# A change to a kernel

A Trainium2 kernel in raw Bass. Each change is traced through the code before it is run; then its result is given, and at the end why.

## The inputs

From the reference program:

~~~python
D_MODEL = 2048
BATCH = 1
SEQ = 512
DEPTH = 1
DEC_BATCH = 8
DEC_SEQ = 1
PAST_LEN = 2048
PAGE_SIZE = 128
MIX_DIM = D_MODEL
CONV_DIM = MIX_DIM // 4
CONV_W = 3
HG_DIM = MIX_DIM // 4
HG_HEADS = 4
HG_DK = HG_DIM // HG_HEADS
HG_CHUNK = 16
HEAD_DIM = 64
ATTN_DIM = MIX_DIM - CONV_DIM - HG_DIM
N_HEADS = ATTN_DIM // HEAD_DIM
N_KV_HEADS = N_HEADS // 4
Q_PER_KV = N_HEADS // N_KV_HEADS
KV_DIM = N_KV_HEADS * HEAD_DIM
WINDOW = 128
N_GROUPS = 4
EXPERTS_PER_GROUP = 4
N_EXPERTS = N_GROUPS * EXPERTS_PER_GROUP
TOP_K = 2
D_EXPERT = D_MODEL // 4
ALPHA = (2 * DEPTH) ** 0.25
BETA = (8 * DEPTH) ** -0.25
LN_EPS = 1e-5
RMS_EPS = 1e-6
SPLIT_SIZES = (CONV_DIM, CONV_DIM, CONV_DIM, HG_DIM, HG_DIM, HG_DIM, HG_DIM, ATTN_DIM, KV_DIM, KV_DIM)
IN_DIM = sum(SPLIT_SIZES)
kernel_name = "hymba_hybrid_conv_hgrn2_swa_hmoe_step"
F32 = jnp.float32
_drawn_inputs = setup_inputs
def setup_inputs(seed: int = 0) -> dict:
    key = jax.random.key(seed)
    ks = jax.random.split(key, 24)
    nrm = lambda k, shape, scale: jax.random.normal(k, shape, F32) * scale
    w_buf = min(WINDOW, PAST_LEN)
    return {
        "x_prompt": nrm(ks[0], (BATCH, SEQ, D_MODEL), 1.0),
        "x_sample": nrm(ks[1], (DEC_BATCH, DEC_SEQ, D_MODEL), 1.0),
        "state_conv": nrm(ks[2], (DEPTH, DEC_BATCH, CONV_W - 1, CONV_DIM), 1.0),
        "state_hgrn": nrm(ks[3], (DEPTH, DEC_BATCH, HG_HEADS, HG_DK, HG_DK), 0.5),
        "cache_k_win": nrm(ks[4], (DEPTH, DEC_BATCH, w_buf, N_KV_HEADS, HEAD_DIM), 1.0),
        "cache_v_win": nrm(ks[5], (DEPTH, DEC_BATCH, w_buf, N_KV_HEADS, HEAD_DIM), 1.0),
        "w_in": nrm(ks[6], (DEPTH, D_MODEL, IN_DIM), D_MODEL ** -0.5),
        "w_out": nrm(ks[7], (DEPTH, MIX_DIM, D_MODEL), BETA * MIX_DIM ** -0.5),
        "conv_w": nrm(ks[8], (DEPTH, CONV_W, CONV_DIM), CONV_W ** -0.5),
        "hg_lb_param": nrm(ks[9], (DEPTH, HG_DIM), 1.0),
        "hg_gain": 1.0 + nrm(ks[10], (DEPTH, HG_DK), 0.02),
        "attn_sinks": nrm(ks[11], (DEPTH, N_HEADS), 1.0),
        "ln1_g": 1.0 + nrm(ks[12], (DEPTH, D_MODEL), 0.02),
        "ln1_b": nrm(ks[13], (DEPTH, D_MODEL), 0.02),
        "w_group": nrm(ks[14], (DEPTH, D_MODEL, N_GROUPS), D_MODEL ** -0.5),
        "b_group": nrm(ks[15], (DEPTH, N_GROUPS), 0.01),
        "w_router": nrm(ks[16], (DEPTH, D_MODEL, N_EXPERTS), D_MODEL ** -0.5),
        "b_router": nrm(ks[17], (DEPTH, N_EXPERTS), 0.01),
        "w_gate": nrm(ks[18], (DEPTH, N_EXPERTS, D_MODEL, D_EXPERT), D_MODEL ** -0.5),
        "w_up": nrm(ks[19], (DEPTH, N_EXPERTS, D_MODEL, D_EXPERT), D_MODEL ** -0.5),
        "w_down": nrm(ks[20], (DEPTH, N_EXPERTS, D_EXPERT, D_MODEL), BETA * D_EXPERT ** -0.5),
        "ln2_g": 1.0 + nrm(ks[21], (DEPTH, D_MODEL), 0.02),
        "ln2_b": nrm(ks[22], (DEPTH, D_MODEL), 0.02),
    }
def setup_inputs(seed=0):
    import zlib
    import numpy as np
    out = dict(_drawn_inputs(seed))
    spreads = {}
    factors = {'hg_gain': 21.57,
     'b_group': 168.698,
     'b_router': 27.406,
     'ln2_g': 20.894,
     'ln2_b': 21.545,
     'attn_sinks': 9.04}
    for name, (base, spread) in spreads.items():
        noise = np.random.default_rng([zlib.crc32(name.encode()), seed]).standard_normal(out[name].shape)
        drawn = base * np.exp(spread * noise) if base else spread * noise
        out[name] = __import__('jax').numpy.asarray(drawn.astype(out[name].dtype))
    for name, factor in factors.items():
        out[name] = (out[name] * factor).astype(out[name].dtype)
    return out
~~~

## The kernel

This version passes the check below. Parts that the changes do not touch are left out, as marked.

~~~python
import math
from contextlib import ExitStack
import numpy as np
import concourse.bass as bass
from concourse import mybir
F32 = mybir.dt.float32
F32R = mybir.dt.float32r
F16 = mybir.dt.float16
I32 = mybir.dt.int32
ALU = mybir.AluOpType
ACT = mybir.ActivationFunctionType
AX = mybir.AxisListType
D = 2048
# ... lines 14 to 16 left out
NT, TT = 5, T // 5
KC = D // 128
# ... lines 19 to 86 left out
def build(nc, a, o):
    MIX = schedule()
    x1_rows = nc.dram_tensor("x1_rows", [T, D], F32, kind="Internal").ap()
    p_rows = nc.dram_tensor("p_rows", [T, D], F32, kind="Internal").ap()
    y_rows = nc.dram_tensor("y_rows", [T, D], F32, kind="Internal").ap()
    base = (nc.sbuf_base + 63) // 64 * 64
    def sb(name, shape, dt, off):
        return nc.alloc_sbuf_tensor_at(name, shape, dt, offset=base + off)
# ... lines 95 to 100 left out
    O_RING = 7168
    RAW = sb("RAW", [128, 2, 2048], F32, O_RING)
    HI = sb("HI", [128, 2, 2048], F32R, O_RING + 16384)
    LO = sb("LO", [128, 2, 2048], F32R, O_RING + 32768)
    O_XT = O_RING + 49152
# ... lines 106 to 112 left out
    EARLY_HL = sb("EARLY_HL", [128, 16, T], F32R, O_PR)
    EARLY_AT = [(12, 13), (14, 15), (0, 1)]
    SC = sb("SC", [128, 4, 256], F32, O_T)
    PT = sb("PT", [128, 2, 4, 128], F32, O_T + 4096)
    VT = sb("VT", [128, 4, 128], F32, O_T + 8192)
    KCA = sb("KCA", [128, DB, 128], F32, O_T + 10240)
    VCA = sb("VCA", [128, DB, 128], F32, O_T + 14336)
    SELF = sb("SELF", [DB, 2, 128], F32, O_T + 18432)
    KTS = sb("KTS", [128, DB, 128], F32, O_T)
    SST = sb("SST", [128, 64], F32, O_T + 19456)
    SSR = sb("SSR", [64, 128], F32, O_T + 19712)
    PST = sb("PST", [128, 64], F32, O_T + 20224)
    PF = sb("PF", [128, SEQ], F32, O_T)
    SF = sb("SF", [128, SEQ], F32, O_T + 2048)
    AT = sb("AT", [128, 4, 128], F32, O_T + 4096)
    TMP = sb("TMP", [128, T], F32, O_T + 6144)
    VTK = sb("VTK", [128, 4, 128], F32, O_T + 8256)
    EF = sb("EF", [128, 2, T], F32, O_T + 10304)
    QF = sb("QF", [128, 2, T], F32, O_T + 14464)
    S0 = sb("S0", [128, DB, 128], F32, O_T + 18624)
    CVO = sb("CVO", [128, 4, 18], F32, O_T + 22720)
    R = sb("R", [TT, NT, D], F32, O_PR)
    NRT = 8
    RT = sb("RT", [128, NRT, T], F32, O_Y)
    LG = sb("LG", [TT, D], F32, O_Y + NRT * T * 4)
    GB5 = sb("GB5", [5, D], F32R, O_Y + NRT * T * 4 + 8192)
    RAW5 = R[0:5, 0:4, 1536:2048]
    WR = sb("WR", [128, KC, 20], F32, 2048)
    GB1 = sb("GB1", [128, 2, KC], F32, 2048 + KC * 80)
    GW = sb("GW", [128, KC, 20], F32, 2048 + KC * 88)
    O_RT = O_PR + 40960
    rt = [O_RT]
    def small(name, shape, dt=F32):
        n = int(np.prod(shape[1:])) * 4
        off = rt[0]
        rt[0] += (n + 31) // 32 * 32
        return sb(name, shape, dt, off)
    NRAW, NHL = 6, 3
# ... lines 151 to 156 stand in the diff
    XGF = sb("XGF", [128, KC, 128], F32, O_M + 8192)
    XGL = sb("XGL", [128, KC, 128], F32R, O_M + 16384)
    YO = sb("YO", [128, D], F32, O_M + 24576)
    H = sb("H", [128, 512], F32, O_M + 32768)
    SG = sb("SG", [128, 512], F32, O_M + 34816)
# ... lines 162 to 170 stand in the diff
    X8, Q8 = (sb(n, [128, 2, 64], F32, O_8 + 512 * k) for k, n in enumerate(("X8", "Q8")))
    LG8, LB8 = (sb(n, [128, 64], F32, O_8 + 2048 + 256 * k) for k, n in enumerate(("LG8", "LB8")))
    ROWS = sb("ROWS", [128, 128], F32, O_8 + 2560)
    BANK = nc.alloc_psum_tensor("BANK", [128, 8, 512], F32)
    SINK = SM[:, 0:16]
    GAIN = SM[:, 16:17]
    LBP = SM[:, 20:24]
    LB0 = SM[:, 24:28]
    OML = SM[:, 28:32]
    LBT = SM[:, 32:36]
    EPS_LN = SM[:, 36:37]
    EPS_RMS = SM[:, 37:38]
    SINKC = SM[:, 38:40]
    CW = SM[:, 40:52]
    HIST = SM[:, 64:128].rearrange("p (j b r) -> p j b r", j=4, b=DB)
    MX = SM[:, 128:144].rearrange("p (k j) -> p k j", j=4)
    MXS = SM[:, 144:150]
    DEC = SM[:, 152:156]
    FS = [SM[:, 160:168], SM[:, 168:176]]
    ST = SM[:, 176:326].rearrange("p (i n s) -> p i n s", i=NT, n=5)
    EPS_LN2 = SM[:, 52:53]
    MV2 = SM[:, 348:364].rearrange("p (i s) -> p i s", i=NF)
    S8 = SM[:, 368:376]
    SEL5, SGN5 = SM[0:5, 53:54], SM[0:5, 54:55]
    MV = SM[:, 328:348].rearrange("p (i s) -> p i s", i=NT)
    with ExitStack() as ctx:
        def sem(name):
            return ctx.enter_context(nc.semaphore(name))
        s_const = sem("const_in")
        s_ones = sem("ones_set")
        s_x = [sem(f"x_in{g}") for g in range(8)]
        s_xh = sem("x_hi")
        s_xl = sem("x_lo")
        s_raw = [sem(f"weights_in{s}") for s in range(2)]
        s_hi = sem("weights_hi")
        s_lo = sem("weights_lo")
        s_w0 = [sem(f"first_weights_in{k}") for k in range(4)]
        s_acc = sem("proj_ready")
# ... lines 209 to 223 left out
        s_self = sem("self_rows_in")
        s_w_kv = sem("kv_states_out")
        s_m = [sem(f"sample_{n}") for n in ("kt", "kt_copied", "scores", "scores_copied", "turned", "max", "exp", "probs", "pt", "pt_copied", "out")]
        h_clamp = sem("hg_clamped")
        h_e = sem("hg_exp")
        h_f = sem("hg_f")
        h_g = sem("hg_logf")
        h_fac = sem("hg_factors_exp")
        h_mul = sem("hg_factors_ready")
        h_k = sem("hg_k_ready")
        h_gc = sem("hg_gate_clamped")
        h_ge = sem("hg_gate_exp")
        h_upd = sem("hg_sums_updated")
        h_lev = sem("hg_level_ready")
        h_acc = sem("hg_level_added")
        h_vt = sem("hg_v_turned")
        h_vtc = sem("hg_v_copied")
        h_fin = sem("hg_final_exp")
        h_ks = sem("hg_k_to_end")
        h_kt = sem("hg_k_turned")
        h_ktc = sem("hg_k_copied")
        h_u = sem("hg_u_ready")
        h_st = sem("hg_states_ready")
        h_s0 = sem("hg_state_in")
        h_vb = sem("hg_v_spread")
        h_sn = sem("hg_sample_states")
        h_o = sem("hg_out_ready")
        h_sq = sem("hg_squares")
        h_ss = sem("hg_square_sums")
        h_rt = sem("hg_root")
        h_out = sem("hg_states_out")
        c_out = sem("conv_states_out")
        s_yh = sem("mix_hi")
        s_yl = sem("mix_lo")
        s_ym = sem("mix_early_moved")
        s_r = [sem(f"residual_in{k}") for k in range(NRT)]
        s_ob = sem("out_ready")
        s_rt = sem("out_added")
        s_turn = sem("residual_turned")
# ... lines 263 to 269 stand in the diff
        s_c5 = sem("ln1_shift_ready")
        s_t5 = sem("ln1_shift_turned")
        s_l5 = sem("ln1_shift_copied")
        s_q = sem("ln1_shift_product")
        s_x1 = sem("x1_ready")
        s_x1w = sem("x1_out")
        s_log = sem("logits_ready")
        s_rc = sem("route_consts")
        r_e = sem("route_exp_in")
        r_x = sem("route_exp")
        r_hot = sem("route_hot")
        r_rank = sem("route_rank")
        r_tab = sem("route_onehots")
        r_tabm = sem("route_table")
        r_tix = sem("route_tokens")
        r_idx = sem("route_indices")
        b_raw = [sem(f"expert_in{s}") for s in range(NRAW)]
        b_hi = sem("expert_hi")
        b_lo = [sem(f"expert_lo{s}") for s in range(NHL)]
        b_used = sem("expert_used")
        b_xg = sem("tokens_in")
        b_tx = sem("tokens_turned")
        b_ix = sem("gather_indices")
        b_iy = sem("scatter_indices")
        b_xh = sem("tokens_hi")
        b_xl = sem("tokens_lo")
        b_sg = sem("silu_ready")
        b_h = sem("h_ready")
        b_th = sem("h_turned")
        b_hh = sem("h_hi")
        b_hl = sem("h_lo")
        b_y = sem("down_copied")
        b_yw = sem("block_out")
        s_passed = sem("waits_passed")
        s_y0 = sem("y_rows_set")
        f_in = [sem(f"y_in{i}") for i in range(NF)]
        f_in8 = sem("y_in_samples")
        f_ln = sem("ln2_in")
# ... lines 308 to 331 left out
        HOT = small("HOT", [TT, 2, NT, 16])
        PM = small("PM", [TT, 2, NT, 16])
        GM, GS, DIF, V1, V2, TMIN = (small(n, [TT, NT]) for n in ("GM", "GS", "DIF", "V1", "V2", "TMIN"))
        CT = small("CT", [TT, 16, NT])
        PX = [small(f"PX{k}", [TT, 24]) for k in range(2)]
        POS = small("POS", [TT, 2, NT])
        NBK = small("NBK", [TT, 2 * NT])
        GE = small("GE", [TT, 2 * NT, MAXB + 2])
        ONE = small("ONE", [TT, 2 * NT, MAXB + 1])
        NB1 = MAXB + 1
        OH = sb("OH", [TT, 2, NT, 128], F32R, O_M + 24576)
        TB = sb("TB", [TT, 2 * NT, 4 * NB1 + 4], F32R, O_M + 24576 + 5120)
        TABF = small("TABF", [128, NB1])
        TIX = small("TIX", [128, MAXB + 1], I32)
        YIX = small("YIX", [128, MAXB + 1], I32)
        TIXC = small("TIXC", [128, 1], I32)
        YIXC = small("YIXC", [128, 1], I32)
        EBC = small("EBC", [TT, MAXB + 1, 16])
        EBF = small("EBF", [TT, 32])
        EBI = small("EBI", [1, 32], I32)
        C5 = sb("C5", [TT, NT, 5], F32R, rt[0])
        L5 = sb("L5", [5, T], F32R, rt[0] + 128)
        L50 = sb("L50", [5, 128], F32R, rt[0] + 2208)
        S5 = sb("S5", [128, 5], F32R, rt[0] + 2720)
        RS4 = sb("RS4", [TT, NT, 4], F32R, rt[0] + 2752)
        VALR = sb("VALR", [TT, 2 * NT, 4], F32R, rt[0] + 2848)
        GWS = sb("GWS", [128, 2, 20], F32, rt[0] + 3008)
        RS0 = sb("RS0", [128, 1], F32, rt[0] + 3168)
        TRIR = sb("TRIR", [TT, 2, TT], F32R, rt[0] + 3200)
        def used(eng, u):
            if u < NU:
                eng.wait_ge(s_acc, 2 * u + 2)
            else:
                eng.wait_ge(s_ob, 2 * (u - NU) + 2)
        block = ctx.enter_context(nc.Block())
        def acc(m):
            return BANK[:, m % 3, 0:HALF]
        MB = [BANK[:, 3 + k, :] for k in range(5)]
# ... lines 370 to 375 stand in the diff
            eng.sem_inc(s_passed, 1)
        @block.sync
        def _(sp):
            def unit(u, w):
                if u == 2:
                    sp.wait_ge(s_acc, 2)
                elif u > 2:
                    sp.wait_ge(s_lo, u - 2)
                if u == 3:
                    sp.wait_ge(s_acc, 3)
                sp.dma_start(RAW[:, u % 2, :], w).then_inc(s_raw[u % 2], 16)
            xr = a["xT"].rearrange("p (g n) -> p g n", g=8)
            for k in range(4):
                sp.dma_start(RAW[:, 0, 512 * k:512 * k + 512], a["w_in"][0, :, 512 * k:512 * k + 512]).then_inc(s_w0[k], 16)
                for g in (2 * k, 2 * k + 1):
                    sp.dma_start(Y[:, 2 * g:2 * g + 2, :], xr[:, g, :]).then_inc(s_x[g], 16)
            unit(1, a["w_in"][1])
            unit(2, a["w_in"][2])
            for t, s in ((IDENT, "ident"), (NDIST, "ndist"), (MASK, "mask")):
                sp.dma_start(t[:], a[s]).then_inc(s_const, 16)
            sp.dma_start(NDS[:, :, 1:128], a["nds"][:, :, 0:127]).then_inc(s_const, 16)
            for t, s in ((SINK, "sink"), (SINKC[0:64, :], "sinkc"), (GAIN, "gain"), (LBP, "lbp"), (CW, "cw"), (SM[:, 64:128], "hist")):
                sp.dma_start(t, a[s]).then_inc(s_const, 16)
            kc = a["cache_k"].rearrange("b s n -> s b n")
            vc = a["cache_v"].rearrange("b s n -> s b n")
            def caches(t):
                if t:
                    sp.wait_ge(s_grp, t)
                    sp.wait_ge(s_w_kv, 128 * t)
                for dst, src in ((KCA, kc), (VCA, vc)):
                    sp.dma_start(dst[:, :, :], src[:, :, 128 * t:128 * t + 128]).then_inc(s_kc, 16)
            def att_setup(t):
                sp.wait_ge(s_vt, 2 * t + 2)
                sp.wait_ge(s_kc, 32 * (t + 1))
                sp.dma_start(KCA[0:1, :, :], SELF[:, 0, :]).then_inc(s_self, 16)
                sp.dma_start(VCA[0:1, :, :], SELF[:, 1, :]).then_inc(s_self, 16)
                k_slot = slot(ATT0[t])
                sp.dma_start(o["kp"][t], k_slot[:, SEQ - WIN:SEQ]).then_inc(s_w_kv, 16)
# ... lines 414 to 425 left out
            def hg3(h):
                sp.wait_ge(h_st, h + 1)
                sp.dma_start(o["hp"][h], SF[:, 384:512]).then_inc(h_out, 16)
                sp.wait_ge(h_sn, 2 * h + 2)
                sp.dma_start(o["hs"][h], S0[:, :, :]).then_inc(h_out, 16)
            for q in range(NQ):
                if q % 4 == 0 and 3 <= q // 4 + 2 < NU:
                    unit(q // 4 + 2, a["w_in"][q // 4 + 2])
                if q == 5:
                    caches(0)
                elif q == 62:
                    caches(1)
                for what, n in MIX[q]:
                    if what == "att_setup":
                        pass
                    elif what == "att_turn" and n % 8 == 1:
                        att_setup(n // 8)
                    elif what == "smp0":
                        smp0(n)
                    elif what == "hg_k":
                        if n == 0:
                            sp.wait_ge(s_grp, 2)
                            sp.wait_ge(s_w_kv, 256)
                        hg_states(n)
                    elif what == "hg3":
                        hg3(n)
            for k in range(2):
                unit(NU + k, a["w_out"][k])
            sp.wait_ge(s_grp, 10)
            sp.wait_ge(h_out, 128)
            sp.dma_start(o["cs"], CVO[:, :, :]).then_inc(c_out, 16)
            sp.wait_ge(c_out, 16)
            def residual(m):
                if m < NRT:
                    sp.wait_ge(s_yl, m + 1)
                else:
                    sp.wait_ge(s_log, (m - NRT) // 4 + 1)
                sp.dma_start(RT[:, m % NRT, :], a["xT"][:, T * m:T * m + T]).then_inc(s_r[m % NRT], 16)
# ... lines 464 to 475 stand in the diff
                sp.dma_start(RAWB[:, s, :], w).then_inc(b_raw[s], 16)
            p_out = p_rows.rearrange("(i p) d -> p i d", p=TT)
            for n in range(KC):
                if n + 2 < KC:
                    unit(NU + n + 2, a["w_out"][n + 2])
                if n + 4 < KC:
                    residual(n + 4)
                if n in (6, 10, 14):
                    sp.wait_ge(s_rcp, NT * (n // 4))
                    c0 = 512 * (n // 4 - 1)
                    sp.dma_start(p_out[:, :, c0:c0 + 512], R[:, :, c0:c0 + 512]).then_inc(s_x1w, 16)
                if n == 0:
                    sp.wait_ge(s_yl, KC)
                    sp.dma_start(WR[:, :, :], a["wr"]).then_inc(s_wr, 16)
                    sp.dma_start(GB1[:, :, :], a["gb1"]).then_inc(s_wr, 16)
                    sp.dma_start(LG[:, :], a["ln1g"]).then_inc(s_lg, 16)
                    for t, s in ((TRI, "tri"), (IOS, "ios"), (THB, "thb"), (IO24, "io24"), (IO4, "io4"), (IO16, "io16"), (CUTS, "cuts"), (VAL, "val"), (LIM, "lim"), (RB, "rb")):
                        sp.dma_start(t[:], a[s]).then_inc(s_rc, 16)
                if n == 2:
                    sp.wait_ge(s_ob, 2)
                    sp.wait_ge(s_ym, 2 * EARLY)
                    sp.dma_start(R[0:3, 0:4, 1536:2048], a["ln1g"][0:3, :].rearrange("r (q n) -> r q n", q=4)).then_inc(s_lg, 16)
                    sp.dma_start(R[3:5, 0:4, 1536:2048], a["ln1b"][0:2, :].rearrange("r (q n) -> r q n", q=4)).then_inc(s_lg, 16)
            sp.wait_ge(s_lo, NU + 15)
            for i in range(NRAW):
                if i == 2:
                    sp.wait_ge(s_rcp, 4 * NT)
                    sp.dma_start(p_out[:, :, 1536:1920], R[:, :, 1536:1920]).then_inc(s_x1w, 16)
                    sp.wait_ge(s_ob, 2 * KC)
# ... lines 505 to 510 stand in the diff
                sp.wait_ge(s_x1, q if q <= EARLY_X1 else q + 4)
                sp.dma_start(x1_rows[i * TT:(i + 1) * TT, :], R[:, i, :]).then_inc(s_x1w, 16)
            sp.wait_ge(r_idx, 1)
# ... lines 514 to 530 stand in the diff
                e = sp.value_load(EBI[0:1, bass.ds(j - 1, 1)], min_val=0, max_val=NE - 1)
# ... lines 532 to 538 stand in the diff
            gate_up(1, 0)
            down(1, 8)
            with sp.Fori(2, MAXB) as j:
                with sp.If(j < nb):
                    gate_up(j, 0)
                    down(j, 8)
            down(nb, 0)
            sp.wait_ge(b_lo[2], 4 * nb)
            passed(sp)
            for t, w in ((LG2, "ln2g"), (LB2, "ln2b")):
                sp.dma_start(t[0:64, :], a[w][0:64, :]).then_inc(f_ln, 16)
                sp.dma_start(t[64:128, :], a[w][0:64, :]).then_inc(f_ln, 16)
            for t, w in ((LG8, "ln2g"), (LB8, "ln2b")):
                sp.dma_start(t[:, :], a[w][0:4, :].rearrange("r (c n) -> (r c) n", c=32)).then_inc(f_ln, 16)
            sp.wait_ge(b_used, 12 * nb)
            passed(sp)
            sp.wait_ge(b_yw, 16 * nb + 16)
            passed(sp)
            for i in range(NF):
                sp.dma_start(X2[:, i, :], y_rows[128 * i:128 * i + 128, :]).then_inc(f_in[i], 16)
                if i == 0:
                    sp.dma_start(X8[:, :, :], y_rows[SEQ:T, :].rearrange("(g r) (c n) -> (r c) g n", g=2, c=32)).then_inc(f_in8, 16)
            sp.wait_ge(f_y8, 1)
            sp.dma_start(o["ys"].rearrange("(g r) (c n) -> (r c) g n", g=2, c=32), Q8[:, :, :]).then_inc(f_out, 16)
            for i in range(NF):
                sp.wait_ge(f_y, i + 1)
                sp.dma_start(o["yp"][128 * i:128 * i + 128, :], YA[:, i, :]).then_inc(f_out, 16)
            sp.wait_ge(f_out, 16 * (NF + 1))
            sp.wait_ge(s_w_kv, 256)
            sp.wait_ge(h_out, 128)
            sp.wait_ge(c_out, 16)
        @block.gpsimd
        def _(pool):
            def lo(u):
                pool.wait_ge(s_hi, u + 1)
                pool.tensor_tensor(LO[:, u % 2, :], RAW[:, u % 2, :], HI[:, u % 2, :].bitcast(F32), ALU.subtract).then_inc(s_lo, 1)
            pool.memset(ONES[:, :], 1.0).then_inc(s_ones, 1)
            pool.wait_ge(s_lo, NU + 1)
            for u in range(NU + 2, NU + 16):
# ... lines 578 to 626 left out
        def _(act):
# ... lines 628 to 632 left out
            def hi(u):
# ... lines 634 to 636 left out
                act.activation(HI[:, u % 2, :], RAW[:, u % 2, :], ACT.Copy).then_inc(s_hi, 1)
# ... lines 638 to 754 left out
                        hg_prep(n)
                    elif what == "hg_factor":
                        hg_factor(n)
                    elif what == "hg_final":
                        hg_final(n)
                    elif what in ("hg1", "hg3", "hg5"):
                        hg(int(what[2:]), n)
                    elif what == "early":
                        act.wait_ge(s_grp, 7)
                        for c in range(EARLY):
                            act.activation(EARLY_HL[:, EARLY_AT[c][0], :], Y[:, c, :], ACT.Copy).then_inc(s_yh, 1)
            copy_proj(2 * NU - 1)
            act.wait_ge(s_acc, 2 * NU)
            for k, c in enumerate(CHUNKS):
                if c in (11, 14, 15):
                    act.wait_ge(s_grp, {11: 8, 14: 9, 15: 10}[c])
                if k >= EARLY:
                    act.activation(XH[:, c, :], Y[:, c, :], ACT.Copy).then_inc(s_yh, 1)
                if k == 8:
                    hi(NU + 1)
            act.wait_ge(s_yl, EARLY)
            for c in range(EARLY):
                for k, dst in enumerate((XH, XL)):
                    act.activation(dst[:, c, :], EARLY_HL[:, EARLY_AT[c][k], :].bitcast(F32), ACT.Copy).then_inc(s_ym, 1)
            act.wait_ge(h_out, 128)
            for n in range(KC):
                if 1 <= n < KC - 1:
                    hi(NU + n + 1)
                if n == 4:
                    act.wait_ge(s_lg, 48)
                    act.activation(GB5[:, :].rearrange("p (q n) -> p q n", q=4), RAW5, ACT.Copy).then_inc(s_hi5, 1)
            act.wait_ge(s_var, 1)
            act.activation(MV[0:TT, :, 2:3], MV[0:TT, :, 1:2], ACT.Sqrt, bias=EPS_LN[0:TT, :]).then_inc(s_sd, 1)
            act.wait_ge(r_e, 1)
            act.activation(G4[1][:, :, :], G4[1][:, :, :], ACT.Exp).then_inc(r_x, 1)
            act.wait_ge(r_e, 2)
            act.activation(DIF[:, :], DIF[:, :], ACT.Exp).then_inc(r_x, 1)
            act.wait_ge(s_t5, 1)
            act.activation(L5[:, 0:4 * TT], BANK[0:5, 7, 0:4 * TT], ACT.Copy).then_inc(s_l5, 1)
# ... lines 794 to 801 stand in the diff
            act.sem_inc(b_hi, 8)
            act.wait_ge(s_t5, 3)
            act.activation(L50[:, :], BANK[0:5, 3, 0:128], ACT.Copy).then_inc(s_l5, 1)
            act.wait_ge(r_idx, 1)
            nb = act.value_load(EBI[0:1, 31:32], min_val=8, max_val=MAXB - 1) + 1
            def silu(j):
                act.wait_ge(b_used, 12 * j + 4 if not isinstance(j, int) else 8)
                act.activation(SG[:, :], BANK[:, 0, :], ACT.Silu).then_inc(b_sg, 1)
            def token_hi(g, j):
                act.wait_ge(b_tx, 4 * j + g + 1)
                act.activation(XGH[:, 4 * g:4 * g + 4, :], BANK[:, 2 + g % 2, :].rearrange("p (c n) -> p c n", c=4), ACT.Copy).then_inc(b_xh, 1)
            def h_hi(j):
                act.wait_ge(b_th, j + 1)
                act.activation(HTH[:, :, :], BANK[:, 6, :].rearrange("p (c n) -> p c n", c=4), ACT.Copy).then_inc(b_hh, 1)
            def out_copy(n, i, j):
                act.wait_ge(b_used, 12 * j - 3 + i)
                act.activation(YO[:, 512 * n:512 * n + 512], BANK[:, 4 + n % 2, :], ACT.Copy).then_inc(b_y, 1)
            act.sem_inc(b_y, 2)
            for g in range(4):
                act.wait_ge(b_tx, g + 1)
                act.activation(XGF[:, 4 * g:4 * g + 4, :], BANK[:, 2 + g % 2, :].rearrange("p (c n) -> p c n", c=4), ACT.Copy).then_inc(b_xh, 1)
            for i in range(2):
                bhi(i, 0, 1)
            silu(0)
            for g in range(4):
                token_hi(g, 1)
            with act.Fori(1, MAXB) as j:
                with act.If(j < nb):
                    h_hi(j - 1)
                    for i in range(2, 10):
                        bhi(i, 0, j)
                    silu(j)
                    token_hi(0, j + 1)
                    bhi(10, 0, j)
                    act.wait_ge(b_yw, 16 * j)
                    out_copy(0, 8, j)
                    token_hi(1, j + 1)
                    bhi(11, 0, j)
                    out_copy(1, 9, j)
# ... lines 841 to 853 left out
            def samples_sd():
                act.wait_ge(f_t8, 2)
                act.activation(S8[:, 4:6], BANK[:, 7, 2:4], ACT.Sqrt, bias=EPS_LN2, scale=1.0 / D).then_inc(f_v8, 1)
            for i in range(NF):
                act.wait_ge(f_in[i], 16)
                act.activation(YB[:, i, :], X2[:, i, :], ACT.Copy, scale=-1.0 / D, accum_out=MV2[:, i, 0:1]).then_inc(f_mu, 1)
                act.wait_ge(f_mu, i + 1)
                done(act.activation(YB[:, i, :], X2[:, i, :], ACT.Square, bias=MV2[:, i, 0:1], accum_out=MV2[:, i, 1:2]))
                act.activation(MV2[:, i, 2:3], MV2[:, i, 1:2], ACT.Sqrt, bias=EPS_LN2, scale=1.0 / D).then_inc(f_sd, 1)
# ... lines 863 to 865 left out
        def _(dve):
# ... lines 867 to 878 left out
            def lo(u):
                dve.wait_ge(s_hi, u + 1)
                dve.tensor_tensor(LO[:, u % 2, :], RAW[:, u % 2, :], HI[:, u % 2, :].bitcast(F32), ALU.subtract).then_inc(s_lo, 1)
# ... lines 882 to 1100 left out
            for n in range(KC):
# ... lines 1102 to 1115 left out
                if n == 0:
                    dve.wait_ge(s_wr, 32)
# ... lines 1118 to 1215 left out
            gate = VAL[:, :, :, 1:2].rearrange("p c i k -> p (c i) k")
            done(dve.tensor_copy(VALR[:, :, 1:2], gate))
            done(tt(VALR[:, :, 2:3], gate, VALR[:, :, 1:2].bitcast(F32), ALU.subtract))
            tt(TB[:, :, 0:4 * NB1].rearrange("p x (k j) -> p x k j", k=4), ONE[:, :, :].unsqueeze(2).to_broadcast([TT, 2 * NT, 4, NB1]),
               VALR[:, :, :].bitcast(F32).unsqueeze(3).to_broadcast([TT, 2 * NT, 4, NB1]), ALU.mult)
            tt(TB[:, :, 4 * NB1:4 * NB1 + 4].rearrange("p (c i) k -> p c i k", c=2), ONE[:, :, 0:1].rearrange("p (c i) k -> p c i k", c=2).to_broadcast([TT, 2, NT, 4]),
               RS4[:, :, :].bitcast(F32).unsqueeze(1).to_broadcast([TT, 2, NT, 4]), ALU.mult)
            tt(OH[:, :, :, :].rearrange("p c i n -> p (c i) n"), bc(SLOT[:, :].unsqueeze(1), TT, 2 * NT, 128), bc(pos.unsqueeze(2), TT, 2 * NT, 128),
               ALU.is_equal).then_inc(r_tab, 1)
            def x1_quarter(q):
                i, c0 = q // 4, 512 * (q % 4)
                dve.wait_ge(s_q, q + 1 if q < 2 else q + 5)
                dve.scalar_tensor_tensor(R[:, i, c0:c0 + 512], R[:, i, c0:c0 + 512], MV[0:TT, i, 2:3], BANK[0:TT, q_bank(q), :], ALU.mult, ALU.add).then_inc(s_x1, 1)
            def first_tokens(g):
                x = XG[:, :].rearrange("p (a k) -> p k a", k=KC)[:, 4 * g:4 * g + 4, :]
                dve.wait_ge(s_q, 2 + g + 1)
                dve.scalar_tensor_tensor(x, x, RS0[:, 0:1], BANK[:, Q0_BANK[g], :].rearrange("p (k a) -> p k a", k=4), ALU.mult, ALU.add).then_inc(s_x1, 1)
            dve.wait_ge(r_tabm, 1)
            tab = BANK[:, 2, 0:4 * NB1].rearrange("p (k j) -> p k j", k=4)
            own = BANK[:, 2, 4 * NB1:4 * NB1 + 4]
            ts(TIXC[:, :], tab[:, 0, 0:1], ROW_SKIP, LIM[:, 0:1], ALU.add, ALU.min).then_inc(r_tix, 1)
            dve.tensor_copy(S5[:, 0:2], own[:, 2:4])
            dve.tensor_copy(S5[:, 2:3], own[:, 2:3]).then_inc(s_c5, 1)
            dve.tensor_copy(RS0[:, :], own[:, 0:1])
            ts(TIX[:, :], tab[:, 0, :], ROW_SKIP, LIM[:, 0:1], ALU.add, ALU.min)
            ts(YIX[:, :], tab[:, 0, :], ROW_SKIP, None, ALU.add)
            done(dve.tensor_copy(TABF[:, :], tab[:, 1, :]))
            done(tt(RS0[:, :], RS0[:, :], own[:, 1:2], ALU.add))
            done(tt(TABF[:, :], TABF[:, :], tab[:, 2, :], ALU.add))
            done(tt(EBC[:, :, :], bc(bstart.unsqueeze(1), TT, MAXB + 1, 16), bc(IO24[:, :].unsqueeze(2), TT, MAXB + 1, 16), ALU.is_le))
            done(dve.tensor_reduce(EBF[:, 0:MAXB + 1], EBC[:, :, :], AX.X, ALU.add))
            ts(EBF[:, 31:32], PX[0][:, 23:24], -1.0, None, ALU.add)
            done(ts(EBF[:, 0:MAXB + 1], EBF[:, 0:MAXB + 1], -1.0, None, ALU.add))
            done(dve.tensor_copy(EBI[:, :], EBF[0:1, :]))
            dve.sem_inc(r_idx, 1)
            dve.wait_ge(s_x1w, 16 * 5)
            for q in range(EARLY_X1):
                x1_quarter(q)
# ... lines 1254 to 1260 stand in the diff
                dve.wait_ge(b_sg, j + 1)
                if not isinstance(j, int) or j >= 1:
                    dve.wait_ge(b_th, j)
                dve.scalar_tensor_tensor(H[:, :], SG[:, :], TABF[:, bass.ds(j, 1)], BANK[:, 1, :], ALU.mult, ALU.mult).then_inc(b_h, 1)
            def token_lo(g, j):
                dve.wait_ge(b_xh, 4 * j + g + 1)
                dve.tensor_tensor(XGL[:, 4 * g:4 * g + 4, :], BANK[:, 2 + g % 2, :].rearrange("p (c n) -> p c n", c=4),
                                  XGH[:, 4 * g:4 * g + 4, :].bitcast(F32), ALU.subtract).then_inc(b_xl, 1)
            def h_lo(j):
                dve.wait_ge(b_hh, j + 1)
                dve.tensor_tensor(HTL[:, :, :], BANK[:, 6, :].rearrange("p (c n) -> p c n", c=4), HTH[:, :, :].bitcast(F32),
                                  ALU.subtract).then_inc(b_hl, 1)
            for s, n in enumerate((3, 3, 2)):
                dve.sem_inc(b_lo[s], n)
            dve.sem_inc(b_xl, 4)
            dve.wait_ge(b_yw, 16)
            for g in range(4):
                first_tokens(g)
            for q in range(EARLY_X1, 4 * NT):
                x1_quarter(q)
            for i in range(2):
                blo(i, 0, 1)
            h_made(0)
            for g in range(4):
                token_lo(g, 1)
            with dve.Fori(1, MAXB) as j:
                with dve.If(j < nb):
                    h_lo(j - 1)
                    for i in range(2, 10):
                        blo(i, 0, j)
                    h_made(j)
                    token_lo(0, j + 1)
                    blo(10, 0, j)
                    token_lo(1, j + 1)
                    blo(11, 0, j)
                    token_lo(2, j + 1)
                    blo(0, 0, j + 1)
                    token_lo(3, j + 1)
# ... lines 1299 to 1305 left out
            def samples_centre():
                dve.wait_ge(f_t8, 1)
                done(ts(S8[:, 0:2], BANK[:, 7, 0:2], -1.0 / D, None, ALU.mult))
# ... lines 1309 to 1317 left out
            def centred(i):
                dve.wait_ge(f_mu, i + 1)
                dve.scalar_tensor_tensor(YA[:, i, :], X2[:, i, :], MV2[:, i, 0:1], LG2[:, :], ALU.add, ALU.mult)
            def finished(i):
                dve.wait_ge(f_sd, i + 1)
                done(dve.reciprocal(MV2[:, i, 2:3], MV2[:, i, 2:3]))
                dve.scalar_tensor_tensor(YA[:, i, :], YA[:, i, :], MV2[:, i, 2:3], LB2[:, :], ALU.mult, ALU.add).then_inc(f_y, 1)
# ... lines 1325 to 1328 left out
            for i in range(NF):
# ... lines 1330 to 1332 left out
                if i + 1 < NF:
                    centred(i + 1)
        @block.tensor
        def _(pe):
# ... lines 1337 to 1352 left out
            def unsplit(u, hf, c):
                w = RAW[:, u % 2, :].rearrange("p (c n) -> p c n", c=KC)
# ... lines 1355 to 1619 left out
            pe.transpose(BANK[0:5, 3, 0:128], S5[:, :].bitcast(F32), IDENT[:, :]).then_inc(s_t5, 1)
            pe.wait_ge(s_l5, 3)
            for g in range(4):
                own = GB5[:, :].rearrange("r (a k) -> r k a", k=KC)[:, 4 * g:4 * g + 4, :]
                pe.matmul(BANK[:, Q0_BANK[g], :], L50[:, :], own, start=True, stop=True).then_inc(s_q, 1)
            for q in range(2, EARLY_X1):
                shift_quarter(q)
            pe.wait_ge(r_idx, 1)
            nb = pe.value_load(EBI[0:1, 31:32], min_val=8, max_val=MAXB - 1) + 1
            def tokens(g, j):
                if isinstance(j, int) and j == 0:
                    pe.wait_ge(s_x1, EARLY_X1 + g + 1)
                    if g >= 2:
                        pe.wait_ge(b_xh, g - 1)
                elif g == 0:
                    pe.wait_ge(b_xg, 16 * j)
                if not isinstance(j, int) or j >= 1:
                    pe.wait_ge(b_xl, 4 * j + g - 1)
                for c in range(4):
                    ins = pe.transpose(BANK[:, 2 + g % 2, 128 * c:128 * c + 128], XG[:, 4 * g + c:D:KC], IDENT[:, :])
                ins.then_inc(b_tx, 1)
            def ready(i, m0, j):
                s = (2 + i) % NHL
                pe.wait_ge(b_lo[s], (8 + i) // NHL + 1 + 4 * (j - 1))
                return HIB[:, s, :].rearrange("p (c n) -> p c n", c=4), LOB[:, s, :].rearrange("p (c n) -> p c n", c=4)
            def gate_up(j, m0):
                pe.wait_ge(b_xl, 4 * j + 4)
                pe.wait_ge(b_h, j)
                for i in range(8):
                    hw, lw = ready(i, m0, j)
                    b = BANK[:, i % 2, :]
                    for c in range(4):
                        cc = 4 * (i // 2) + c
                        pe.matmul(b, XGH[:, cc, :], hw[:, c, :], start=(cc == 0), stop=False)
                        pe.matmul(b, XGL[:, cc, :], hw[:, c, :], start=False, stop=False)
                        ins = pe.matmul(b, XGH[:, cc, :], lw[:, c, :], start=False, stop=(cc == KC - 1))
                    ins.then_inc(b_used, 1)
            def first_gate_up():
# ... lines 1658 to 1665 stand in the diff
                        if c == 3:
                            ins.then_inc(b_used, 1)
                        if q < 4 * NT:
                            shift_quarter(q)
                            shift_quarter(q + 1)
                            q += 2
            def turn_h(j):
                pe.wait_ge(b_h, j + 1)
                if not isinstance(j, int):
                    pe.wait_ge(b_hl, j)
                for c in range(4):
                    ins = pe.transpose(BANK[:, 6, 128 * c:128 * c + 128], H[:, c:512:4], IDENT[:, :])
                ins.then_inc(b_th, 1)
            def down(n, i, j):
                if n == 0:
                    pe.wait_ge(b_hl, j)
                pe.wait_ge(b_y, 4 * (j - 1) + n + 1)
                hw, lw = ready(i, 0, j)
                b = BANK[:, 4 + n % 2, :]
                for c in range(4):
                    pe.matmul(b, HTH[:, c, :], hw[:, c, :], start=(c == 0), stop=False)
                    pe.matmul(b, HTL[:, c, :], hw[:, c, :], start=False, stop=False)
                    ins = pe.matmul(b, HTH[:, c, :], lw[:, c, :], start=False, stop=(c == 3))
                ins.then_inc(b_used, 1)
            for g in range(4):
                tokens(g, 0)
            first_gate_up()
            for g in range(4):
                tokens(g, 1)
            turn_h(0)
            with pe.Fori(1, MAXB) as j:
                with pe.If(j < nb):
                    gate_up(j, 0)
                    for n in range(4):
                        tokens(n, j + 1)
                        down(n, 8 + n, j)
                    turn_h(j)
            for n in range(4):
# ... lines 1704 to 1708 left out
def kernel(x_prompt, x_sample, state_conv, state_hgrn, cache_k_win, cache_v_win,
           w_in, w_out, conv_w, hg_lb_param, hg_gain, attn_sinks, ln1_g, ln1_b,
           w_group, b_group, w_router, b_router, w_gate, w_up, w_down, ln2_g, ln2_b):
# ... lines 1712 to 1715 left out
    arrays = {
# ... lines 1717 to 1719 left out
        "w_gate": A(w_gate)[0].reshape(NE, 128, KC * 512),
        "w_up": A(w_up)[0].reshape(NE, 128, KC * 512),
        "w_down": A(w_down)[0].reshape(NE, 128, 4, D),
# ... lines 1723 to 1734 left out
        "ln1g": np.broadcast_to(A(ln1_g)[0], (TT, D)),
        "ln1b": np.broadcast_to(A(ln1_b)[0], (TT, D)),
        "ln2g": np.broadcast_to(A(ln2_g)[0], (TT, D)),
        "ln2b": np.broadcast_to(A(ln2_b)[0], (TT, D)),
# ... lines 1739 to 1763 left out
    outs = {"yp": (SEQ, D), "ys": (DB, D), "cs": (128, 4, 18), "hp": (4, 128, 128), "hs": (4, 128, DB, 128),
# ... lines 1765 to 1773 left out
    return (
        r["yp"].reshape(1, SEQ, D),
        r["ys"].reshape(DB, 1, D),
# ... lines 1777 to 1785 left out
~~~

## The check

Each version is built for the chip and then run in the instruction-level simulator with its race detector on. The run must end, and the outputs must be finite and agree with the reference within bounds. A version can fail by a data race, a semaphore race, a deadlock, NaN or inf, wrong values, a read of memory that it has not written, or a refusal by the build. The simulator fills memory that was never written with NaN and refuses most reads of bytes that still belong to an earlier tile.

## Change 1, to the kernel above

~~~diff
--- before.py
+++ after.py
@@ -151,6 +151,7 @@
     RAWB = sb("RAWB", [128, NRAW, 2048], F32, O_RING)
     HIB = sb("HIB", [128, NHL, 2048], F32R, O_RING + 49152)
     LOB = sb("LOB", [128, NHL, 2048], F32R, O_RING + 73728)
+    RAW67 = [sb(f"RAW{6 + k}", [128, 2048], F32, O_RING + 49152 + 8192 + 24576 * k) for k in range(2)]
     O_M = O_RING + 98304
     XG = sb("XG", [128, D], F32, O_M)
     XGH = sb("XGH", [128, KC, 128], F32R, O_M + 8192)
@@ -162,9 +163,9 @@
     HTH = sb("HTH", [128, 4, 128], F32R, O_M + 36864)
     HTL = sb("HTL", [128, 4, 128], F32R, O_M + 38912)
     NF = 4
-    LG2 = sb("LG2", [128, D], F32, O_RING)
-    LB2 = sb("LB2", [128, D], F32, O_RING + 8192)
-    YA = sb("YA", [128, NF, D], F32, O_RING + 16384)
+    LG2 = sb("LG2", [128, D], F32, O_RING + 32768)
+    LB2 = sb("LB2", [128, D], F32, O_RING + 40960)
+    YA = sb("YA", [128, NF, D], F32, O_RING)
     YB = sb("YB", [128, NF, D], F32, O_RING + 49152)
     X2 = sb("X2", [128, NF, D], F32, O_PR)
     O_8 = O_PR + NF * D * 4
@@ -263,7 +264,7 @@
         s_rcp = sem("residual_copied")
         s_gw = sem("router_scaled")
         s_lg = sem("ln1_in")
-        s_wr = sem("router_in")
+        s_wr = sem("router_and_two_tiles_in")
         s_var = sem("ln_var")
         s_sd = sem("ln_sd")
         s_hi5 = sem("ln1_rows_hi")
@@ -370,6 +371,8 @@
         Q0_BANK = (0, 1, 4, 5)
         def q_bank(q):
             return 6 + q % 2 if q < EARLY_X1 else (6, 7, 4, 5)[q % 4]
+        def first_tile(i):
+            return RAWB[:, i, :] if i < NRAW else RAW67[i - NRAW][:, :]
         def slot(u):
             return PR[:, u % 16, :]
         def passed(eng):
@@ -464,12 +467,12 @@
             for m in range(4):
                 residual(m)
             def bload(i, m0, w, j):
-                s = (2 + i) % NRAW if m0 is not None else i % NRAW
+                s = i % NRAW
                 if m0 is None:
-                    if i >= NRAW:
-                        sp.wait_ge(b_used, i - NRAW + 1)
-                elif isinstance(j, int) and i < NRAW:
-                    sp.wait_ge(b_used, 3 + i)
+                    sp.dma_start(first_tile(i), w).then_inc(b_raw[s] if i < NRAW else s_wr, 16)
+                    return
+                if isinstance(j, int) and i < NRAW:
+                    sp.wait_ge(b_used, i + 1)
                 else:
                     sp.wait_ge(b_lo[(2 + i) % NHL], (2 + i) // NHL + 1 + 4 * (j - 1))
                     passed(sp)
@@ -505,6 +508,8 @@
                 bload(i, None, (a["w_gate"], a["w_up"])[i % 2][0, :, 2048 * (i // 2):2048 * (i // 2) + 2048], 0)
             sp.wait_ge(s_rcp, 5 * NT)
             sp.dma_start(p_out[:, :, 1920:2048], R[:, :, 1920:2048]).then_inc(s_x1w, 16)
+            for i in range(NRAW, 8):
+                bload(i, None, (a["w_gate"], a["w_up"])[i % 2][0, :, 2048 * (i // 2):2048 * (i // 2) + 2048], 0)
             sp.wait_ge(s_x1w, 16 * 5)
             def x1_out(i):
                 q = 4 * i + 4
@@ -514,17 +519,17 @@
             nb = sp.value_load(EBI[0:1, 31:32], min_val=8, max_val=MAXB - 1) + 1
             x1_out(0)
             sp.wait_ge(b_yw, 16)
-            for i in range(NRAW, 8):
-                x1_out(i - NRAW + 1)
-                bload(i, None, (a["w_gate"], a["w_up"])[i % 2][0, :, 2048 * (i // 2):2048 * (i // 2) + 2048], 0)
-            for i in range(3, NT):
+            for i in range(1, 3):
                 x1_out(i)
             def y_set(i):
                 sp.dma_start(y_rows[i * TT:(i + 1) * TT, :], R[:, i, :]).then_inc(s_y0, 16)
             def gate_up(j, m0):
                 e = sp.value_load(EBI[0:1, bass.ds(j, 1)], min_val=0, max_val=NE - 1)
                 for i in range(8):
-                    if isinstance(j, int) and i >= 3:
+                    if isinstance(j, int) and i == 1:
+                        x1_out(3)
+                        x1_out(4)
+                    if isinstance(j, int) and 3 <= i < 3 + NT:
                         y_set(i - 3)
                     bload(i, m0, (a["w_gate"], a["w_up"])[i % 2][bass.ds(e, 1), :, 2048 * (i // 2):2048 * (i // 2) + 2048].rearrange("a p n -> p (a n)"), j)
             def down(j, first):
@@ -532,7 +537,7 @@
                 for n in range(4):
                     w = a["w_down"][bass.ds(e, 1), :, :, 512 * n:512 * n + 512].rearrange("a p c n -> p (a c) n")
                     i = first + n
-                    s = (2 + i) % NRAW
+                    s = i % NRAW
                     sp.wait_ge(b_lo[(2 + i) % NHL], (2 + i) // NHL + 1 + 4 * (j - 1))
                     passed(sp)
                     sp.dma_start(RAWB[:, s, :].rearrange("p (c n) -> p c n", c=4), w).then_inc(b_raw[s], 16)
@@ -794,8 +799,8 @@
             act.wait_ge(s_t5, 2)
             act.activation(L5[:, 4 * TT:T], BANK[0:5, 7, 0:TT], ACT.Copy).then_inc(s_l5, 1)
             def bhi(i, m0, j):
-                s, r = (2 + i) % NHL, (2 + i) % NRAW
-                act.wait_ge(b_raw[r], 16 * ((8 + i) // NRAW + 1) + 32 * (j - 1))
+                s, r = (2 + i) % NHL, i % NRAW
+                act.wait_ge(b_raw[r], 16 * (2 + i // NRAW) + 32 * (j - 1))
                 if not isinstance(j, int) or i >= 2:
                     act.wait_ge(b_used, 12 * j + i - 6)
                 act.activation(HIB[:, s, :], RAWB[:, r, :], ACT.Copy).then_inc(b_hi, 1)
@@ -1254,7 +1259,7 @@
             dve.wait_ge(r_idx, 1)
             nb = dve.value_load(EBI[0:1, 31:32], min_val=8, max_val=MAXB - 1) + 1
             def blo(i, m0, j):
-                s, r = (2 + i) % NHL, (2 + i) % NRAW
+                s, r = (2 + i) % NHL, i % NRAW
                 dve.wait_ge(b_hi, 12 * j + i - 3)
                 dve.tensor_tensor(LOB[:, s, :], RAWB[:, r, :], HIB[:, s, :].bitcast(F32), ALU.subtract).then_inc(b_lo[s], 1)
             def h_made(j):
@@ -1658,8 +1663,8 @@
                 pe.wait_ge(b_xh, 4)
                 q = EARLY_X1
                 for i in range(8):
-                    pe.wait_ge(b_raw[i % NRAW], 16 * (i // NRAW + 1))
-                    w = RAWB[:, i % NRAW, :].rearrange("p (c n) -> p c n", c=4)
+                    pe.wait_ge(b_raw[i] if i < NRAW else s_wr, 16 if i < NRAW else 64)
+                    w = first_tile(i).rearrange("p (c n) -> p c n", c=4)
                     for c in range(4):
                         cc = 4 * (i // 2) + c
                         ins = pe.matmul(BANK[:, i % 2, :], XGF[:, cc, :], w[:, c, :], start=(cc == 0), stop=(cc == KC - 1))
~~~

### Trace

1. The diff in order.
 - `RAW67`: two [128, 2048] F32 tiles at O_RING+57344 and O_RING+81920.
 - `LG2`, `LB2` move to O_RING+32768 and +40960; `YA` moves to O_RING+0.
 - `s_wr` changes its name string.
 - `first_tile(i)` picks RAWB slot i or RAW67.
 - `bload`: slot `i % NRAW`; first tiles have no b_used wait and signal b_raw or s_wr; block 1 waits `b_used >= i + 1`.
 - Tiles 6 and 7 load before the s_x1w wait.
 - x1_out(1), (2) come first; (3), (4) move into gate_up(1) at i == 1; the y_set bound is explicit.
 - `down`, `bhi`, `blo` use slot `i % NRAW`; `bhi` has a new b_raw count.
 - PE `first_gate_up` waits on b_raw[i] at 16 or s_wr at 64.

2. Addresses relative to O_RING. RAWB is 0..49152. HIB slots start at 49152, 57344, 65536; LOB slots at 73728, 81920, 90112. RAW67[0] is exactly HIB slot 1 (57344..65536), RAW67[1] exactly LOB slot 1 (81920..90112). No allocation grows.

3. Can the split for block 1 overwrite tiles 6 and 7 before PE reads them? `s = (2 + i) % NHL`: i=0 gives slot 2, i=1 slot 0, i=2 slot 1. bhi(0) and bhi(1) run without a b_used wait, but write 65536..73728 and 49152..57344, outside RAW67[0]. bhi(2) waits b_used >= 12 + 2 - 6 = 8, which is all eight first tiles consumed. On the LOB side blo(0) writes 90112.. and blo(1) 73728..81920; neither touches 81920..90112. blo(2) waits b_hi >= 12 + 2 - 3 = 11. ACT adds 8, then bhi(0), (1), (2) bring 9, 10, 11, so blo(2) inherits the b_used 8 wait. Closed.

4. What lived in those bytes before? O_XT = O_RING+49152 starts the out-projection operand area; its exact layout is in left-out lines. A [128, 16, 520] F32 tensor is 33280 bytes per partition, so two of them, XH and XL, would span O_XT..+66560 and cover both new tiles. Their last readers are the projection matmuls signalling s_ob. The sp loop runs `sp.wait_ge(s_ob, 2 * KC)` at i == 2, before the new loads, and s_ob 32 is the count of all 16 units in two halves. The matmuls complete in program order by the Trainium skill (TensorE: Matmul & The Clock Gate). GB5 and LG lie at O_Y, a separately named offset; no printed line puts it over the new tiles. No printed tensor meets them otherwise.

5. Is s_wr shared safely? WR and GB1 add 32. The printed waiter is `dve.wait_ge(s_wr, 32)` at n == 0. Tiles 6 and 7 are issued after `sp.wait_ge(s_rcp, 5 * NT)`, which is raised by later residual copies, so the new increments follow that wait. PE wants 64 = 2·16 + 2·16, the full total, for both i = 6 and i = 7. Two DMAs on one semaphore are dangerous only at intermediate values, per the Trainium skill (DMA: Bandwidth & Descriptors); 64 requires both to have landed. A waiter of s_wr in left-out lines is not assumed.

6. RAWB slots and reuse. First tiles 0..5 fill slots 0..5, each b_raw at 16. Block 1, i=0: slot 0, wait b_used >= 1, raised by PE after tile 0. i=5: slot 5, b_used >= 6. Each second fill follows PE's own wait at 16. i=6: slot 0, wait b_lo[2] >= 8//3 + 1 = 3; b_lo[2] starts at 2 and blo(0) makes 3. i=11: slot 5, b_lo[1] >= 13//3 + 1 = 5; b_lo[1] starts at 3, blo(2) makes 4, blo(5) makes 5, and tile 5 held slot 5. Twelve tiles per block is two turns of six, so block 2's i=0 again takes slot 0, previously tile 6: wait b_lo[2] >= 1 + 4 = 5; tiles 0, 3, 6 bring 3, 4, 5. Correct.

7. Counts for bhi: `16 * (2 + i // NRAW) + 32 * (j - 1)`. j=1, i=0: 32, the second fill of slot 0. i=6: 48. i=11: 48 on slot 5. j=2, i=0: 64, the fourth fill. The last tiles, down(nb, 0), have i = 0..3 in slots 0..3: 32 + 32(nb-1), matching 1 + 2(nb-1) + 1 fills. Tiles 6 and 7 no longer add to b_raw[0] and [1], and the formula reflects that.

8. Does moving x1_out make a cycle? sp waits b_used >= 1 for bload(0), issues it, then x1_out(3) and x1_out(4); the last waits s_x1 >= 20 + 4 = 24. DVE produces those from s_q, raised by shift_quarter inside first_gate_up. That routine needs b_xh 4 and tiles 0..7. ACT does the four XGF copies before any bhi, and all eight tiles were issued earlier without waiting on b_used. ACT stuck in bhi(1) for b_raw[1] >= 32 holds up neither these PE matmuls nor the DVE quarters, which precede blo. Any pool gather of x1_rows feeds `tokens(g, 1)`, after first_gate_up. sp advances.

9. Do y_set and R stay ordered? y_set(0..4) occur at i = 3..7 of gate_up(1), after x1_out(4) waited for all of s_x1. The five x1_out DMAs are all issued: 0, then 1 and 2, then 3 and 4. With a register j both conditions are false, so the Fori body issues none.

10. Tail memory. down(nb, 0) uses slots 0..3; slots 4 and 5 last held tiles 10 and 11 of block nb-1. LG2 and LB2 now occupy exactly slots 4 and 5 (32768..49152). Their loads follow `b_lo[2] >= 4 * nb`; tile 3 of block nb brings (8+3)//3 + 1 + 4(nb-1) = 4nb, after DVE's reads of tiles 10 and 11. ACT's reads preceded them through b_hi. YA covers slots 0..3, written by DVE after its own last blo, whose b_hi waits cover ACT's reads, and after f_mu. f_in follows sp's wait on b_used 12·nb, too. The four YA rows are 32768 bytes and end where LG2 starts.

11. Operand forms: `first_tile(i)` is [128, 2048] F32 in both cases; the rearrange to (c=4, n=512) fits, and XGF is F32 too. The DMA source slice is [128, 2048]. Every RAW67 byte is written by its DMA before the s_wr 64 wait passes.

12. Forecast: no fault follows from the printed lines. The riskiest new access is the load of tiles 6 and 7 into HIB and LOB slot 1; it closes in front by `sp.wait_ge(s_ob, 2 * KC)` and behind by bhi(2)'s b_used wait at 8. The remaining doubt is the left-out layout near O_XT and any unseen s_wr waiter. A pass is expected.

Verdict before the run: it passes the check (chance of passing: 90 in 100).

### Result

The version passed the check. It also gave the right result on a Trainium2 chip.

## Why change 1 passed

A near version failed with a semaphore race:

~~~text
SemaphoreRace: PE (I-10207) waits for semaphore $215 expert_in0 >= 16, which can be met by SP (I-422) (incremented it to 16) and also by SP (I-433) (incremented it to 32): on hardware the wait may pass after either.
~~~

From that version to this one:

~~~diff
--- before.py
+++ after.py
@@ -265,5 +265,5 @@
         s_gw = sem("router_scaled")
         s_lg = sem("ln1_in")
-        s_wr = sem("router_in")
+        s_wr = sem("router_and_two_tiles_in")
         s_var = sem("ln_var")
         s_sd = sem("ln_sd")
@@ -470,10 +470,8 @@
                 s = i % NRAW
                 if m0 is None:
-                    sp.dma_start(first_tile(i), w).then_inc(b_raw[s], 16)
+                    sp.dma_start(first_tile(i), w).then_inc(b_raw[s] if i < NRAW else s_wr, 16)
                     return
                 if isinstance(j, int) and i < NRAW:
                     sp.wait_ge(b_used, i + 1)
-                    if i < 2:
-                        sp.wait_ge(b_raw[i], 32)
                 else:
                     sp.wait_ge(b_lo[(2 + i) % NHL], (2 + i) // NHL + 1 + 4 * (j - 1))
@@ -803,5 +801,5 @@
             def bhi(i, m0, j):
                 s, r = (2 + i) % NHL, i % NRAW
-                act.wait_ge(b_raw[r], 16 * (2 + i // NRAW + (r < 2)) + 32 * (j - 1))
+                act.wait_ge(b_raw[r], 16 * (2 + i // NRAW) + 32 * (j - 1))
                 if not isinstance(j, int) or i >= 2:
                     act.wait_ge(b_used, 12 * j + i - 6)
@@ -1666,5 +1664,5 @@
                 q = EARLY_X1
                 for i in range(8):
-                    pe.wait_ge(b_raw[i % NRAW], 16 * (i // NRAW + 1))
+                    pe.wait_ge(b_raw[i] if i < NRAW else s_wr, 16 if i < NRAW else 64)
                     w = first_tile(i).rearrange("p (c n) -> p c n", c=4)
                     for c in range(4):
~~~

The place most easily broken is the completion count of the two extra first tiles. The near version signalled tile 6 on `b_raw[0]`, the semaphore of tile 0, and nothing ordered its issue after PE's wait for tile 0 or after the completion of tile 0's load. The message names PE waiting for `expert_in0 >= 16`, met by SP I-422 or I-433; by the order of the increments in the code, 16 and then 32, these are the loads of tiles 0 and 6. The added `sp.wait_ge(b_raw[i], 32)` came later, before the refill, so it could not order them.

The rule comes from the message: an increment that a wait does not count but that could help to meet it must be ordered after the wait or after the increments that the wait counts. The Trainium skill, DMA: Bandwidth & Descriptors, gives the chip's reason: partial completions of a second DMA can fill the count while the first is still landing. That harm in the near version is not run on a chip.

Here `.then_inc(b_raw[s] if i < NRAW else s_wr, 16)` separates them. Each `b_raw` gets one first fill, and its second follows `sp.wait_ge(b_used, i + 1)`, hence PE's wait for 16. On `s_wr`, PE asks for 64, the total of WR, GB1 and both tiles. DVE's earlier wait for 32 is kept apart by `sp.wait_ge(s_rcp, 5 * NT)`, whose raising lines are left out. `bhi` drops its `(r < 2)` term to match.

The trace in hindsight. The forecast was right. Steps 5 and 6 decided it: 64 on `s_wr` is the sum of four DMAs, and the second fill of each `b_raw` follows PE's wait at 16.

Step 4 has a false sentence: "No printed tensor meets them otherwise." `YB` spans O_RING+49152 to +81920 and covers `RAW67[0]`, 57344 to 65536. It is harmless: `YB` is written after `f_in`, long after tile 6 is consumed.

The counts of steps 3 and 6 to 10 recount correctly. Step 4 guessed the layout at `O_XT`, step 5 assumed who raises `s_rcp`, and step 8 assumed the pool gather. The simulator pass settles the doubts about unseen `s_wr` waiters and that layout for the checker; the chip's correct result agrees.

To carry over. When loads are issued earlier on a semaphore that counts earlier loads, check that each intermediate wait is passed, or the increments it counts are complete, before the next increment can be issued, or that the wait asks for the full total.
